# A change to a kernel

A Trainium2 kernel in raw Bass. Each change is traced through the code before it is run; then its result is given, and at the end why.

## The inputs

From the reference program:

~~~python
D_MODEL = 1024
BATCH = 1
SEQ = 512
DEPTH = 1
POOL_WINDOWS = (2, 4, 8, 16)
POOL_GROUPS = len(POOL_WINDOWS)
POOL_GROUP_DIM = D_MODEL // 16
POOL_WIDTH = POOL_GROUPS * POOL_GROUP_DIM
ATTN_PATTERNS = ((128, 1), (512, 4), (2048, 16))
N_ATTN_GROUPS = len(ATTN_PATTERNS)
HEAD_DIM = 64
HEADS_PER_GROUP = 4
N_ATTN_HEADS = N_ATTN_GROUPS * HEADS_PER_GROUP
ATTN_WIDTH = N_ATTN_HEADS * HEAD_DIM
ATTN_OUT_WIDTH = HEADS_PER_GROUP * HEAD_DIM
ROPE_THETA = 10000.0
BLOCK = 128
N_BRANCHES = 2
IN_WIDTH = POOL_WIDTH + 3 * ATTN_WIDTH + N_BRANCHES * D_MODEL
D_FF = ((8 * D_MODEL // 3 + 255) // 256) * 256
N_MOD = 9
EPS = 1e-6
DEPTH_2 = 2
N_MIXERS = 2
N_CONV_LAYERS = (DEPTH_2 + N_MIXERS - 1) // N_MIXERS
N_ATTN_LAYERS = DEPTH_2 // N_MIXERS
CONV_WIDTH = 3
N_HEADS = 16
KV_LATENT = 128
N_IDX_HEADS = 8
IDX_DIM = 64
TOPK_MAX = 256
Q_BLOCK = 128
ATTN_IN_WIDTH = N_HEADS * KV_LATENT + KV_LATENT + N_IDX_HEADS * IDX_DIM + IDX_DIM + N_IDX_HEADS
N_BUCKETS = 32
def setup_inputs(seed=0):
    out = dict(first_inputs(seed))
    for name, value in second_inputs(seed + 1).items():
        if name != "x":
            out[name + "_2"] = value
    return out
def setup_inputs(seed=0):
    import zlib
    import numpy as np
    out = dict(_drawn_inputs(seed))
    spreads = {}
    factors = {'g_norm_ffn1': 4.297,
     'g_norm_mix': 4.205,
     'pool_scale': 2.729,
     'g_norm_ffn2': 4.483,
     'kv_norm_g_2': 8.0,
     'kidx_ln_g_2': 8.0,
     'kidx_ln_b_2': 8.0,
     'router_bg_2': 6.78,
     'router_be_2': 8.0}
    for name, (base, spread) in spreads.items():
        noise = np.random.default_rng([zlib.crc32(name.encode()), seed]).standard_normal(out[name].shape)
        drawn = base * np.exp(spread * noise) if base else spread * noise
        out[name] = __import__('jax').numpy.asarray(drawn.astype(out[name].dtype))
    for name, factor in factors.items():
        out[name] = (out[name] * factor).astype(out[name].dtype)
    return out
~~~

## The kernel

This version passes the check below. Parts that the changes do not touch are left out, as marked.

~~~python
from contextlib import ExitStack
import numpy as np
import concourse.bass as bass
from concourse import mybir
F32 = mybir.dt.float32
I32 = mybir.dt.int32
U32 = mybir.dt.uint32
F32R = mybir.dt.float32r
ALU = mybir.AluOpType
ACT = mybir.ActivationFunctionType
AXX = mybir.AxisListType.X
P = 128
SEQ = 512
D = 1024
KT = D // P
TT = SEQ // P
# ... lines 17 to 29 left out
IDX_DIM = 64
LATENT = 128
# ... lines 32 to 34 left out
EXPERTS = 64
# ... lines 36 to 39 left out
LANES = 32
QUAD = 4
QUADS = EXPERTS // QUAD
MAX_TURNS = QUADS + PAIRS // LANES
# ... lines 44 to 58 left out
CC = {}
# ... lines 60 to 66 left out
def constants():
# ... lines 68 to 74 left out
    put("before", (p < q).astype(np.float32))
    put("count", np.broadcast_to(np.arange(2 * MAX_TURNS), (P, 2 * MAX_TURNS)))
    put("lane", np.broadcast_to(EXPERTS * (q % LANES) + q // LANES, (P, P)))
# ... lines 78 to 90 left out
    for tile in range(2):
        for half in range(2):
            w = 2 ** (1 + 2 * tile + half)
            at = CC["recip"] + tile * SEQ
            c[64 * half:64 * half + 64, at:at + SEQ] = (np.float32(1) / np.minimum(t + 1, w).astype(np.float32))[None]
# ... lines 96 to 103 left out
class Steps:
    def __init__(self, eng, sem):
        self.eng, self.sem, self.n = eng, sem, 0
    def did(self, ins):
        self.n += 1
        ins.then_inc(self.sem, 1)
    def wait(self):
        self.eng.wait_ge(self.sem, self.n)
def build(nc, A, out):
    with ExitStack() as ctx:
# ... lines 114 to 116 left out
        def sem(name):
            if name not in _sems:
                _sems[name] = ctx.enter_context(nc.semaphore(name))
            return _sems[name]
# ... lines 121 to 139 left out
        ones = sb("ones", [P, P])
        epsc = sb("epsc", [P, 3])
# ... lines 142 to 149 left out
        with nc.sbuf_tensor("arena", [P, 28544], F32) as arena, nc.sbuf_tensor("ring", [P, RING, CHUNK], F32) as ring:
# ... lines 151 to 153 left out
        bank = [ctx.enter_context(nc.psum_tensor(f"bank{i}", [P, 512], F32)) for i in range(8)]
        ident = keep[:, CC["ident"]:CC["ident"] + P]
        causal = keep[:, CC["causal"]:CC["causal"] + P]
        before = keep[:, CC["before"]:CC["before"] + P]
        counting = keep[:, CC["count"]:CC["count"] + 2 * MAX_TURNS]
        lane = keep[:, CC["lane"]:CC["lane"] + P]
        invf = keep[:, CC["invf"]:CC["invf"] + 1]
        def area(at, *shape):
            n = int(np.prod(shape))
            assert at + n <= 28544, (at, shape)
            v = arena[:, at:at + n]
# ... lines 165 to 169 left out
        def rounded(at, a, b):
            assert at + a * b <= 28544
            return parts[:, at:at + a * b].rearrange("p (a b) -> p a b", a=a)
# ... lines 173 to 182 left out
        UP = (rounded(12288, KT, SEQ), rounded(16384, KT, SEQ))
        UP_MIX = (rounded(4096, KT, SEQ), rounded(9728, KT, SEQ))
        WHI = rounded(20480, WBUF, CHUNK)
# ... lines 186 to 188 left out
        WHM = rounded(14432, 3, CHUNK)
        WHG = rounded(20576, 1, CHUNK)
        WHO = rounded(22624, 1, CHUNK)
        WHQ = rounded(2048, 3, CHUNK)
# ... lines 193 to 222 left out
        XTH = rounded(0, TT, D)
        XTL = rounded(12288, KT, SEQ)
        OH = rounded(20480, TT, P)
        OH32 = OH.bitcast(F32)
        EQ = area(20992, 2, TT, P)
        BEFORE = rounded(21504, 1, P)[:, 0]
        ONES = rounded(21632, 1, P)[:, 0]
# ... lines 230 to 236 stand in the diff
        OHT = rounded(26624, 1, SEQ)[:, 0]
        SA = area(27136, 2, P)
        HB = area(27392, 2, P)
        HM = area(27648, 2, P)
        PICK = area(27904, 8)
        NOW = area(27912, 8)
# ... lines 243 to 264 left out
        MASK = rounded(18944, 3, SEQ)
        CAUSAL = rounded(25088, 1, P)
        IDENT = rounded(25216, 1, P)
# ... lines 268 to 285 left out
        def tail_banks(t):
            at = (6, 0, 2, 4)[t]
            return bank[at], bank[at + 1]
# ... lines 289 to 347 left out
        for j in range(4):
            for which, at in enumerate((1024, 2048, 0)):
                stream_a.append((tall(A["conv_w_in"], at + 256 * j, 256), KT, 256,
# ... lines 351 to 379 left out
        for which in "ab":
# ... lines 381 to 391 left out
        for name, which, ns in [
                ("ffn0", "a", [ffn_at(0, c) + w for c in range(FT // 2) for w in range(2)]),
                ("ffn0_out", "a", range(first["ffn0_out"], first["ffn0_out"] + 12)),
                ("mix", "a", [mix_at[c] for c in (0, 1, 2, 3, 4, 5, 6, 8, 9)]),
                ("gates", "a", [mix_at[10 + g] for g in range(8)]),
                ("mix_out", "a", range(first["mix_out"], first["mix_out"] + 4)),
# ... lines 398 to 455 left out
        def landed(eng, which, n, more=0):
# ... lines 457 to 539 left out
        def _(pool):
# ... lines 541 to 570 left out
            st.wait()
# ... lines 572 to 579 left out
            st.wait()
            N = slice(16, 528)
            st.did(pool.tensor_tensor(PS2[:, :, N], PB[:, :, N], PB[:, :, 15:527], ALU.add))
            st.wait()
            st.did(pool.tensor_tensor(PS4[:, :, N], PS2[:, :, N], PS2[:, :, 14:526], ALU.add))
            st.wait()
            st.did(pool.tensor_tensor(PD[0:64, 0], PS2[0:64, 0, N], PRC[0:64, 0], ALU.mult))
            st.wait()
            st.did(pool.tensor_tensor(PD[64:P, 0], PS4[64:P, 0, N], PRC[64:P, 0], ALU.mult))
            st.wait()
            st.did(pool.tensor_tensor(PS2[:, 1, N], PS4[:, 1, N], PS4[:, 1, 12:524], ALU.add))
            st.wait()
            st.did(pool.tensor_tensor(PD[0:64, 1], PS2[0:64, 1, N], PRC[0:64, 1], ALU.mult))
            st.wait()
            st.did(pool.tensor_tensor(PS4[64:P, 1, N], PS2[64:P, 1, N], PS2[64:P, 1, 8:520], ALU.add))
            st.wait()
            st.did(pool.tensor_tensor(PD[64:P, 1], PS4[64:P, 1, N], PRC[64:P, 1], ALU.mult))
            st.wait()
            pool.tensor_tensor(PD, PD, PB[:, :, N], ALU.subtract).then_inc(sem("pool_d"), 1)
            for layer in range(2):
# ... lines 600 to 611 left out
                else:
# ... lines 613 to 629 left out
                    st.wait()
# ... lines 631 to 635 left out
        def _(act):
            st = Steps(act, sem("act_step"))
            A_ = nc.scalar.activation
            act.dma_start(par[:], A["params"]).then_inc(sem("par"), 16)
            act.dma_start(keep[:], A["consts"][:, 0:N_KEEP]).then_inc(sem("keep"), 16)
            def evac(dst, src, s):
                A_(dst, src, ACT.Copy).then_inc(sem(s), 1)
            act.wait_ge(sem("par"), 16)
            A_(csil[:], par[:, PC["c"]:PC["c"] + KT], ACT.Silu).then_inc(sem("csil"), 1)
            act.wait_ge(sem("x_in"), 16)
            for t in range(TT):
                st.did(A_(U[:, 2 * t:2 * t + 2], xtok[:, t].rearrange("p (a b) -> p a b", a=2), ACT.Square,
# ... lines 648 to 651 left out
            def weights_high(i, j=None, more=0):
# ... lines 653 to 658 left out
                A_(buf, ring[:, slots[which][n], 0:nk * cols], ACT.Copy).then_inc(sem("w_high"), 1)
            def tile_high(dst, src):
                A_(dst, src, ACT.Copy).then_inc(sem("t_high"), 1)
# ... lines 662 to 680 left out
            def squares(i, tiles):
                for k in tiles:
                    act.wait_ge(sem("h"), 8 * (i - 1) + k + 1)
                    A_(U[:, k], H[:, k], ACT.Square).then_inc(sem("squares"), 1)
            def norm(i, shift, split=False):
                if i == 0:
                    act.wait_ge(sem("pool_step"), 4)
                    st.wait()
                A_(small[:, 56:57], epsc[:, 0:1], ACT.Sqrt)
# ... lines 690 to 692 left out
                A_(small[:, 48:52], bank[0][:, 0:4] if i else small[:, 60:64], ACT.Sqrt, scale=1.0 / D,
                   bias=epsc[:, 0:1]).then_inc(sem("root"), 1)
# ... lines 695 to 700 left out
                for k in range(KT):
                    act.wait_ge(sem("normed"), 8 * i + k + 1)
                    if split:
                        A_(UP[0][:, k], U[:, k], ACT.Identity, bias=shift(k)).then_inc(sem("t_high"), 1)
                        continue
                    A_(U[:, k], U[:, k], ACT.Identity, bias=shift(k)).then_inc(sem("u"), 1)
# ... lines 707 to 712 left out
            def ffn(i):
                a, silu, base, s0 = sem("ffn_a"), sem("ffn_silu"), FT * i, split_at[f"ffn{i}"]
                def tile(j, r):
                    act.wait_ge(a, j + (base + 1))
                    dst = G[:, j] if isinstance(j, int) else G[:, bass.ds(j, 1)].rearrange("p a s -> p (a s)")
                    A_(dst, bank[2 * (r % 2)][:], ACT.Silu).then_inc(silu, 1)
# ... lines 719 to 737 left out
            def deviation(j, t):
                act.wait_ge(sem("mv"), 4 * j + t + 1)
                A_(SD[:, t:t + 1], MV[:, t, 1:2], ACT.Sqrt, bias=epsc[:, 1:2]).then_inc(sem("sd"), 1)
            def lifted(j, t):
                act.wait_ge(sem("lt"), 8 * j + 2 * t + 1)
                for k in range(4):
                    x = A_(U[:, k, P * t:P * t + P], turned_banks(j, t)[0][:, P * k:P * k + P], ACT.Identity,
                           scale=ln_col(j, "g", k), bias=ln_col(j, "b", k))
# ... lines 746 to 749 left out
            def normal(t):
                act.wait_ge(sem("nmr"), t + 1)
                for h in range(2):
                    x = A_(HT[:, t, 512 * h:512 * h + 512], tail_banks(t)[h][:], ACT.Identity, scale=RS[:, t:t + 1],
                           bias=NMR[:, t:t + 1])
                x.then_inc(sem("xn"), 1)
            def rounded_rows(t):
                act.wait_ge(sem("u_high"), 4 + t + 1)
                act.wait_ge(sem("u_low"), 4 + t + 1)
                A_(UQ[0][:, :, P * t:P * t + P], U[:, :, P * t:P * t + P], ACT.Copy).then_inc(sem("t_high"), 1)
            def layer_norm(j):
                A_(small[:, 56:57], epsc[:, 1:2], ACT.Sqrt)
# ... lines 762 to 774 left out
                if j < 3:
                    lifted(j, 3)
                if j == 1:
                    rounded_rows(2)
                    rounded_rows(3)
                if j in (0, 2):
# ... lines 781 to 788 stand in the diff
                       accum_out=RK[:, 68 + t:69 + t]).then_inc(sem("moe_ge"), 1)
                def residual_back(t):
                    act.wait_ge(sem("xt_low"), 4 * l + t + 1)
                    act.wait_ge(sem("resid_tp"), 4 * l + t + 1)
                    for h in range(2):
                        x = A_(HT[:, t, 512 * h:512 * h + 512], bank[RESID_BANKS[t][h]][:], ACT.Copy)
# ... lines 795 to 798 left out
                A_(RK[:, 76:80], RK[:, 72:76], ACT.Exp).then_inc(sem("moe_ge"), 1)
# ... lines 800 to 806 left out
                def rows_low(i):
                    act.wait_ge(sem("turn_xtp"), i * 2 + 1)
                    for k in range(4):
                        x = A_(XW[:, k], bank[2][:, P * k:P * k + P], ACT.Identity, scale=gpart[:, l, k:k + 1],
                               bias=gpart[:, 2 + l, k:k + 1])
                    x.then_inc(sem("turn_xw"), 1)
                def spread_back(i):
                    act.wait_ge(sem("turn_oht"), i + 1)
                    A_(WL, bank[3][:, 0:1], ACT.Copy).then_inc(sem("turn_wl"), 1)
                    evac(OHT, bank[2][:], "turn_back")
                def gate_part(i, p):
                    act.wait_ge(sem("turn_ab"), i * 2 + (p + 1))
                    A_(SA[:, p], bank[p][:, 0:P], ACT.Silu).then_inc(sem("turn_silu"), 1)
# ... lines 820 to 823 left out
                def weighted(i):
                    act.wait_ge(sem("turn_wl"), i + 1)
                    for h in range(2):
                        act.wait_ge(sem("turn_y"), i * 2 + (h + 1))
                        A_(YH[:, h], bank[4 + h][:], ACT.Copy, scale=WL).then_inc(sem("turn_yh"), 1)
# ... lines 829 to 838 left out
                i0 = first_turn(act, l)
                gathered(i0)
                rows_low(i0)
                one_turn(i0, True)
                act.wait_ge(sem("moe_plan"), l + 1)
                n = last_turn(act, l)
                with act.Fori(i0 + 1, n) as i:
# ... lines 846 to 853 left out
            A_(sinT, TB[:, 0], ACT.Sin).then_inc(sem("tables"), 1)
            A_(cosT, TB[:, 1], ACT.Sin).then_inc(sem("tables"), 1)
# ... lines 856 to 874 left out
            for k in range(2):
                act.wait_ge(sem("yp_mm"), k + 1)
                A_(YP[:, k], bank[6 + k][:], ACT.Copy, scale=col("pool_scale", k)).then_inc(sem("yp"), 1)
            def branch_gate(g):
                act.wait_ge(sem("mix_tile"), MIX + g + 1)
                A_(GT[:, g], bank[7][:], ACT.Sigmoid).then_inc(sem("mix_evac"), 1)
            def exponential(p):
                for s in range(2):
                    u = 2 * p + s
                    act.wait_ge(sem("att_max"), u + 1)
                    A_(S1[:, u % 4], S1[:, u % 4], ACT.Exp, bias=small[:, u:u + 1],
                       accum_out=small[:, 16 + u:17 + u]).then_inc(sem("att_e"), 1)
            def scaled(p):
                for s in range(2):
                    u = 2 * p + s
                    act.wait_ge(sem("att_ri"), u + 1)
                    A_(S1[:, u % 4], S1[:, u % 4], ACT.Copy, scale=small[:, 32 + u:33 + u]).then_inc(sem("att_p"), 1)
            def turned(p):
                act.wait_ge(sem("att_tp"), p + 1)
                act.wait_ge(sem("att_pv"), 2 * p)
                for s in range(2):
                    st.did(A_(PT1[:, s, 0:512], bank[4 + s][:], ACT.Copy))
                A_(PT1[:, :, 512:768], bank[6][:].rearrange("p (s n) -> p s n", s=2), ACT.Copy).then_inc(sem("att_pt"), 1)
# ... lines 898 to 917 left out
            norm(3, lambda k: epsc[:, 2:3], True)
# ... lines 919 to 945 left out
            A_(DS[:, 216:224], DS[:, 192:200], ACT.Sqrt).then_inc(sem("sdev"), 1)
# ... lines 947 to 951 left out
            def query(h):
                act.wait_ge(sem("dsa_q"), h + 1)
                A_(Q2[:, h], query_bank(h)[:], ACT.Copy, scale=-LATENT ** -0.5).then_inc(sem("q2"), 1)
# ... lines 955 to 961 left out
            for qb in range(1, TT):
                for h in range(IDX_HEADS):
# ... lines 964 to 966 left out
                    A_(IR[:, m % 2, 0:(qb + 1) * P], bank[m % 4][:, 0:(qb + 1) * P], ACT.Relu,
                       scale=IDX_DIM ** -0.5).then_inc(sem("idx_relu"), 1)
# ... lines 969 to 1004 left out
        def _(dve):
            st = Steps(dve, sem("dve_step"))
            TSc, STT, TTn = nc.vector.tensor_scalar, nc.vector.scalar_tensor_tensor, nc.vector.tensor_tensor
            def seq(ins):
                st.did(ins)
                st.wait()
# ... lines 1011 to 1030 left out
            def ada_mod(a, r, at=4):
# ... lines 1032 to 1036 left out
                TTn(dst, bank[at + r % 2][:, 0:2 * P:P], b, ALU.add).then_inc(sem("ada_mod"), 1)
# ... lines 1038 to 1051 left out
            def tile_low(m, pair, at, src):
                dve.wait_ge(sem("t_high"), m + 1)
                TTn(pair[1][:, at], src, pair[0][:, at].bitcast(F32), ALU.subtract).then_inc(sem("t_low"), 1)
            def out_low(name, kts, rhs, pair, first_half, presum=None, idle=None, half_at=None):
                n = 2 * -(-kts // 4)
                m = tiles_at[name]
                for q in range(n):
# ... lines 1059 to 1070 left out
                    if presum is not None and q == min(n // 2 + 2, n - 1):
# ... lines 1072 to 1074 left out
                        st.wait()
                        TTn(U[:, 0], U[:, 0], U[:, 2], ALU.add).then_inc(sem("presum"), 1)
            def roots(i):
                dve.wait_ge(sem("root"), i + 1)
                seq(nc.vector.reciprocal(small[:, 52:56], small[:, 48:52]))
                for t in range(TT):
                    TSc(diag[:, t], ident, small[:, 52 + t:53 + t], None, ALU.mult).then_inc(sem("diag"), 1)
# ... lines 1082 to 1100 left out
            def ffn(i):
# ... lines 1102 to 1129 left out
                if i == 0:
# ... lines 1131 to 1136 left out
                    st.wait()
# ... lines 1138 to 1150 left out
            def deep_add(j, t, half, src):
                n = 4 * j + (4 + t if half else t) + 1
                h = HT[:, t, 512 * half:512 * half + 512]
                STT(out=h, in0=h, scalar=ALPHA, in1=src, op0=ALU.mult, op1=ALU.add).then_inc(sem("ht"), 1)
                dve.wait_ge(sem("ht"), n)
                st.did(nc.vector.bn_stats(BNS[:, t, 6 * half:6 * half + 6], h))
            def moments(j, t):
                st.wait()
                nc.vector.bn_aggr(MV[:, t], BNS[:, t]).then_inc(sem("mv"), 1)
            def normal(j, t):
# ... lines 1161 to 1166 left out
                TSc(HT[:, t], HT[:, t], MV[:, t, 0:1], RS[:, t:t + 1], ALU.subtract, ALU.mult).then_inc(sem("xn"), 1)
# ... lines 1168 to 1184 left out
            def token_rest(j, t):
                dve.wait_ge(sem("xt"), 2 * j + t + 1)
                TTn(XTL[:, :, P * t:P * t + P], HT[:, t].rearrange("p (k a) -> p k a", k=KT),
                    XTH[:, t].rearrange("p (k a) -> p k a", k=KT).bitcast(F32), ALU.subtract).then_inc(sem("xt_low"), 1)
# ... lines 1189 to 1207 left out
            def angles():
# ... lines 1209 to 1225 left out
                TSc(ang, ang, top, -top, ALU.min, ALU.max).then_inc(sem("angles"), 1)
            st.did(nc.vector.memset(CZ, 0.0))
            st.wait()
            nc.vector.tensor_copy(CZ[:, :, 0:1], csil[:].unsqueeze(2)).then_inc(sem("ada_cz"), 1)
# ... lines 1230 to 1245 left out
            st.wait()
            for k in range(KT):
                STT(out=U[:, k], in0=H[:, k], scalar=gains[:, k:k + 1], in1=bank[6][:],
# ... lines 1249 to 1253 left out
            for k in range(KT):
                dve.wait_ge(sem("t_high"), tiles_at["ffn0"] + k + 1)
                STT(out=UP[1][:, k], in0=U[:, k], scalar=mod[:, k:k + 1], in1=UP[0][:, k].bitcast(F32),
# ... lines 1257 to 1270 left out
            for r in range(12):
# ... lines 1272 to 1285 left out
                st.wait()
# ... lines 1287 to 1290 left out
            st.wait()
            dve.wait_ge(sem("pool_d"), 1)
            dve.wait_ge(sem("yp"), 2)
            def masked(p):
# ... lines 1295 to 1298 left out
                for s in range(2):
# ... lines 1300 to 1302 left out
                    st.did(STT(out=S[:, 0:512], in0=lo[:], scalar=HEAD ** -0.5, in1=band[:, c],
                               op0=ALU.mult, op1=ALU.add))
                    st.did(STT(out=S[:, 512:640], in0=hi[:, 0:P], scalar=HEAD ** -0.5, in1=causal,
                               op0=ALU.mult, op1=ALU.add))
                    STT(out=S[:, 640:768], in0=hi[:, P:2 * P], scalar=HEAD ** -0.5, in1=mod4,
                        op0=ALU.mult, op1=ALU.add).then_inc(sem("att_s"), 1)
                for s in range(2):
                    u = 2 * p + s
                    st.wait()
# ... lines 1312 to 1335 left out
            for d in range(KT):
# ... lines 1337 to 1341 left out
                st.wait()
# ... lines 1343 to 1360 left out
            st.wait()
            for d in range(KT):
# ... lines 1363 to 1368 left out
                seq(TSc(cv, cu[:, 0:SEQ], col("conv_k", d), None, ALU.mult))
                seq(STT(out=cv, in0=cu[:, 1:SEQ + 1], scalar=col("conv_k", 8 + d), in1=cv, op0=ALU.mult, op1=ALU.add))
                seq(STT(out=cv, in0=cu[:, 2:SEQ + 2], scalar=col("conv_k", 16 + d), in1=cv, op0=ALU.mult, op1=ALU.add))
# ... lines 1372 to 1386 left out
            def moe(l):
# ... lines 1388 to 1390 left out
                best, first_of, best1, best2 = r[:, 0:4], r[:, 4:8], r[:, 8:12], r[:, 12:16]
                oh12, back = r[:, 20:52].rearrange("p (t e) -> p t e", t=TT), r[:, 52:60]
                negm, gden, dif, ex = r[:, 64:68], r[:, 68:72], r[:, 72:76], r[:, 76:80]
                w0, w1, d0, d1 = WT[:, 0:4], WT[:, 4:8], PICK[:, 0:4], PICK[:, 4:8]
                cnt, top4, turns, cum, ones16 = r[:, 144:208], r[:, 208:224], r[:, 224:240], r[:, 240:256], r[:, 256:272]
                whole = r[:, 272:288].bitcast(I32)
# ... lines 1397 to 1404 stand in the diff
                over_g = lambda v: v.unsqueeze(2).broadcast_to([P, TT, GROUPS, PER_GROUP])
                over_8 = lambda v: v.unsqueeze(2).broadcast_to([P, TT, 8])
                back4 = back.unsqueeze(1).broadcast_to([P, TT, 8])
                def leading(values, top, hot):
                    seq(TTn(tie, values, over_8(top), ALU.is_equal))
                    seq(TTn(tie, tie, back4, ALU.mult))
                    seq(nc.vector.tensor_reduce(first_of, tie, AXX, ALU.max))
# ... lines 1412 to 1417 stand in the diff
                        rbias[:, l].unsqueeze(1).broadcast_to([P, TT, 72]), ALU.add))
                groups, choice = LG[:, :, 0:GROUPS], LG[:, :, GROUPS:72]
                seq(nc.vector.tensor_reduce(best, groups, AXX, ALU.max))
                TSc(negm, best, -1.0, None, ALU.mult).then_inc(sem("moe_m"), 1)
                leading(groups, best, oh)
                seq(TTn(pairs(tmp), pairs(choice), over_e(oh), ALU.mult))
                seq(nc.vector.tensor_reduce(el, tmp.rearrange("p t (g e) -> p t e g", g=GROUPS), AXX, ALU.add))
                seq(nc.vector.tensor_reduce(best1, el, AXX, ALU.max))
                leading(el, best1, oh1)
                seq(STT(out=rest8, in0=oh1, scalar=TAKEN, in1=el, op0=ALU.mult, op1=ALU.add))
                seq(nc.vector.tensor_reduce(best2, rest8, AXX, ALU.max))
                leading(rest8, best2, oh2)
                seq(TTn(oh12, oh1, oh2, ALU.add))
                TTn(pairs(EA), over_e(oh), over_g(oh12), ALU.mult).then_inc(sem("moe_ea"), 1)
# ... lines 1432 to 1442 stand in the diff
                seq(nc.vector.tensor_reduce(d1, E1, AXX, ALU.add))
                made = sem("turn_made")
                lanes4 = lane.unsqueeze(1).broadcast_to([P, TT, P])
                over_lanes = lambda v: v.unsqueeze(2).broadcast_to([P, TT, P])
                def picked(i, now):
                    for j in range(2):
# ... lines 1449 to 1456 left out
                    TTn(WS, EQ[:, 0], EQ[:, 1], ALU.add).then_inc(sem("turn_ws"), 1)
                def rows_high(i):
                    dve.wait_ge(sem("turn_xtp"), i * 2 + 2)
                    for k in range(4, KT):
                        x = TSc(XW[:, k], bank[3][:, P * (k - 4):P * (k - 4) + P], gpart[:, l, k:k + 1],
                                gpart[:, 2 + l, k:k + 1], ALU.mult, ALU.add)
# ... lines 1463 to 1469 stand in the diff
                st.wait()
# ... lines 1471 to 1478 stand in the diff
                    st.did(nc.vector.tensor_copy(TURNED, cum[:, QUADS - 1:QUADS]))
                    st.did(TSc(plan[:, 0:1], cum[:, QUADS - 1:QUADS], 0.0, None, ALU.add))
                else:
                    seq(TSc(whole, cum, TURNED, None, ALU.add))
                ended = whole if l else cum
                st.did(TSc(plan[:, 1:2], ended[:, QUADS - 1:QUADS], 1.0, None, ALU.subtract))
                seq(TSc(FREED[:, 1:QUADS], ended[:, 0:QUADS - 1], 1.0, None, ALU.subtract))
                since = counting[:, 0:MAX_TURNS]
                of_layer = bass.ds(i0, MAX_TURNS) if l else slice(0, MAX_TURNS)
                seq(TTn(past, cum.unsqueeze(1).broadcast_to([P, MAX_TURNS, QUADS]),
                        since.unsqueeze(2).broadcast_to([P, MAX_TURNS, QUADS]), ALU.is_le))
                st.did(nc.vector.tensor_reduce(at_quad, past, AXX, ALU.add))
                st.wait()
                dve.wait_ge(sem("ln_vectors"), 32)
                rows_high(i0)
                seq(TTn(past, past, turns.unsqueeze(1).broadcast_to([P, MAX_TURNS, QUADS]), ALU.mult))
                seq(nc.vector.tensor_reduce(before_it, past, AXX, ALU.add))
                st.did(TSc(LANDS[:, of_layer], at_quad, 16.0, 16.0 + 16 * QUADS * l, ALU.mult, ALU.add))
                seq(TTn(before_it, since, before_it, ALU.subtract))
                seq(TSc(before_it, before_it, float(EXPERTS * LANES), None, ALU.mult))
                STT(out=BASE[:, of_layer], in0=at_quad, scalar=float(QUAD), in1=before_it, op0=ALU.mult, op1=ALU.add)\
                    .then_inc(sem("moe_plan"), 1)
                dve.wait_ge(sem("moe_plan"), l + 1)
                def next_picks(i):
                    dve.wait_ge(sem("turn_oht"), i)
                    b = BASE[:, i:i + 1] if isinstance(i, int) else BASE[:, bass.ds(i, 1)]
                    TSc(NOW, PICK, b, None, ALU.subtract).then_inc(sem("turn_now"), 1)
# ... lines 1506 to 1511 left out
                def rest(i):
                    for h in range(2):
                        dve.wait_ge(sem("turn_yh"), i * 2 + (h + 1))
                        STT(out=YL[:, h], in0=bank[4 + h][:], scalar=WL, in1=YH[:, h].bitcast(F32),
                            op0=ALU.mult, op1=ALU.subtract).then_inc(sem("turn_yl"), 1)
                def collect(i, start=False):
# ... lines 1518 to 1520 left out
                    for t in range(TT):
                        if start:
                            dve.wait_ge(sem("resid"), 8 * l + t + 1)
                        for h in range(2):
                            dve.wait_ge(sem("turn_f"), i * 8 + (2 * t + h + 1))
                            H_ = HT[:, t, 512 * h:512 * h + 512]
                            if start:
                                x = STT(out=H_, in0=H_, scalar=ALPHA, in1=bank[6 + h][:], op0=ALU.mult, op1=ALU.add)
# ... lines 1529 to 1539 left out
                one_turn(i0, True)
                collect(i0, True)
                n = last_turn(dve, l)
                with dve.Fori(i0 + 1, n) as i:
# ... lines 1544 to 1563 left out
            TSc(VB[0:HEADS2, 0:512], bank[4][0:HEADS2, :], -1.0, None, ALU.mult).then_inc(sem("vb"), 1)
            TSc(VB[0:HEADS2, 512:640], bank[5][0:HEADS2, 0:P], -1.0, None, ALU.mult).then_inc(sem("vb"), 1)
# ... lines 1566 to 1569 left out
            for t in range(TT):
                at = 200 * (t % 2)
                st.did(nc.vector.tensor_copy(CKV[:, t], bank[6 + t // 2][:, at:at + LATENT]))
            st.wait()
# ... lines 1574 to 1576 left out
            seq(TSc(DS[:, 192:196], DS[:, 192:196], 1.0 / LATENT, RMS_EPS, ALU.mult, ALU.add))
            for t in range(TT):
                at = 200 * (t % 2) + LATENT
                st.did(nc.vector.tensor_copy(KI[:, t, 0:64], bank[6 + t // 2][:, at:at + 64]))
                st.did(TSc(W8[:, t], bank[6 + t // 2][:, at + 64:at + 72], IDX_HEADS ** -0.5, None, ALU.mult))
            st.wait()
            for t in range(TT):
                st.did(nc.vector.tensor_reduce(DS[:, 200 + t:201 + t], KI[:, t, 0:64], AXX, ALU.add))
            st.wait()
            seq(TSc(DS[:, 200:204], DS[:, 200:204], 1.0 / IDX_DIM, None, ALU.mult))
            for t in range(TT):
                st.did(TSc(KI[:, t, 0:64], KI[:, t, 0:64], DS[:, 200 + t:201 + t], None, ALU.subtract))
            st.wait()
# ... lines 1590 to 1592 left out
            seq(TSc(DS[:, 196:200], DS[:, 196:200], 1.0 / IDX_DIM, LN_EPS, ALU.mult, ALU.add))
# ... lines 1594 to 1597 left out
            for t in range(TT):
                STT(out=CKV[:, t], in0=CKV[:, t], scalar=DS[:, 208 + t:209 + t], in1=kvg[:],
                    op0=ALU.mult, op1=ALU.mult).then_inc(sem("ckv"), 1)
            for t in range(TT):
                st.did(STT(out=KI[:, t, 0:64], in0=KI[:, t, 0:64], scalar=DS[:, 212 + t:213 + t], in1=lng[:],
                           op0=ALU.mult, op1=ALU.mult))
            st.wait()
            for t in range(TT):
                st.did(TTn(KI[:, t, 64:128], KI[:, t, 0:64], lnb[:], ALU.add))
            st.wait()
# ... lines 1608 to 1611 left out
            for qb in range(1, TT):
                n = (qb + 1) * P
                acc = SM[:, qb - 1, 0:n]
                for h in range(IDX_HEADS):
                    dve.wait_ge(sem("idx_relu"), m + 1)
                    w = W8[:, qb, h:h + 1]
                    if h == 0:
                        TSc(acc, IR[:, m % 2, 0:n], w, None, ALU.mult).then_inc(sem("idx_acc"), 1)
                    else:
                        STT(out=acc, in0=IR[:, m % 2, 0:n], scalar=w, in1=acc, op0=ALU.mult, op1=ALU.add)\
# ... lines 1622 to 1625 left out
            st.wait()
            for r in range(TOPK // 8):
# ... lines 1628 to 1632 left out
                st.wait()
# ... lines 1634 to 1636 left out
                st.wait()
            TSc(CAUSAL[:, 0], causal, -1.0, None, ALU.mult).then_inc(sem("mask"), 1)
# ... lines 1639 to 1645 left out
            for i in range(len(units) + 8):
                if i < len(units):
# ... lines 1648 to 1650 left out
                    dve.wait_ge(sem("att_mm"), ATT["mm"] + i + 1)
# ... lines 1652 to 1682 left out
        def _(pe):
            mm, tp = nc.tensor.matmul, nc.tensor.transpose
# ... lines 1685 to 1693 left out
            def ada_rows(a):
# ... lines 1695 to 1698 left out
                for half in range(2):
                    for k in range(2):
                        at = 32 * ((2 * half + 2 * a + k) % 4)
# ... lines 1702 to 1788 left out
            def outproj(name, kts, x, norm_no=None):
                i, t = split_at[name], tiles_at[name]
                n = -(-kts // 4)
                def product(half, c, k, d):
                    q = half * n + c
                    at = 4 * (q % 2) + k - 4 * c
# ... lines 1795 to 1819 left out
            def token_output(name, kts, x, turn, logits):
                i, tl, n = split_at[name], tiles_at[name], kts // 4
                def product(half, c, k, t):
                    q = half * n + c
                    at = out_slot(name, q) + k - 4 * c
# ... lines 1825 to 1861 left out
            def logits_of(l, t):
                pe.wait_ge(sem("u_low"), 8 * l + t + 1)
                pe.wait_ge(sem("u_high"), 8 * l + t + 1)
                for k in range(KT):
                    x = mm(bank[0][:, 72 * t:72 * t + 72], U[:, k, P * t:P * t + P], rw[:, l, k],
# ... lines 1867 to 1870 left out
            def rot(r):
# ... lines 1872 to 1877 left out
                mm(bank[4 + r % 2][:], rotm, src, start=True, stop=True).then_inc(sem("rot"), 1)
            landed(pe, "a", mix_at[7])
            w = chunk("a", mix_at[7])
            for k in range(KT):
                pe.wait_ge(sem("u"), k + 1)
                for t in range(TT):
                    x = mm(bank[t][:, 0:256], U[:, k, P * t:P * t + P], w[:, k, :], start=(k == 0), stop=(k == KT - 1))
# ... lines 1885 to 1888 left out
            for m in range(4, MIX):
# ... lines 1890 to 1898 left out
                else:
# ... lines 1900 to 1902 left out
                    for k in range(KT):
                        w = [v[:, at:at + 2, 256 * k:256 * k + 256] for v, at in ((WHM, 1), (ring_low, lo))]
                        for n, (a, b) in enumerate(((UM[0], w[0]), (UM[0], w[1]), (UM[1], w[0]))):
                            x = mm(bank[m % 4][:].rearrange("p (g n) -> p g n", g=2), a[:, k, t:SEQ:CLASSES], b,
# ... lines 1907 to 1914 left out
            for k in range(2):
                mm(bank[6 + k][:], wpool[:, k], PD[:, k], start=True, stop=True).then_inc(sem("yp_mm"), 1)
            def scores(p):
                hp, c = p // CLASSES, p % CLASSES
                pe.wait_ge(sem("att_s"), 2 * p)
                for g in range(3):
                    for s in range(2):
# ... lines 1922 to 1924 left out
                        x = mm(dst, Q[R, 2 * g + hp, c:SEQ:CLASSES], keys, start=True, stop=True)
# ... lines 1926 to 1943 left out
            def values(p):
                hp, c = p // CLASSES, p % CLASSES
                pe.wait_ge(sem("att_pt"), p + 1)
                for j in range(6):
                    v = V[:, 0, j] if j < 4 else V[:, j - 3, c]
                    for s in range(2):
                        h = 2 * hp + s
                        x = mm(bank[4][64 * s:64 * s + 64, 0:P], v[:, 64 * h:64 * h + 64], PT1[:, s, P * j:P * j + P],
# ... lines 1952 to 1972 left out
            for d in range(KT):
# ... lines 1974 to 1977 left out
                for b, y in enumerate((YP, YA)):
                    for k in range(2):
                        x = mm(bank[4 + (2 * d + b) % 4][:], chunk("a", n + b)[:, k, P * d:P * d + P], y[:, k],
# ... lines 1981 to 2020 left out
            token_output("conv_out", KT, UP, lambda t: turn_tokens(0, t), lambda t: logits_of(0, t))
            def moe(l):
                def residual_back(t):
                    for h in range(2):
                        for k in range(4):
                            x = tp(bank[RESID_BANKS[t][h]][:, P * k:P * k + P], U[:, 4 * h + k, P * t:P * t + P], ident)
# ... lines 2027 to 2050 stand in the diff
                        x.then_inc(sem("turn_g"), 1)
                def rows(i):
                    pe.wait_ge(sem("turn_xg"), i * 2 + 2)
                    for h in range(2):
                        for k in range(4):
                            x = tp(bank[2 + h][:, P * k:P * k + P], XG[:, 4 * h + k:4 * h + k + KT * (P - 1) + 1:KT], ident)
                        x.then_inc(sem("turn_xtp"), 1)
                def back(i):
# ... lines 2059 to 2061 left out
                    for t in range(TT):
                        x = mm(bank[3][:, 0:1], WS[:, t], ones[:, 0:1], start=(t == 0), stop=(t == TT - 1))
                    x.then_inc(sem("turn_oht"), 1)
                def up(i, p, landed16):
# ... lines 2066 to 2068 left out
                    for k in range(KT):
                        for e in range(2):
                            for f in range(2):
                                c0 = D_EXP * k + f
                                lanes_at = LANES * (2 * e + f)
                                x = mm(bank[p][lanes_at:lanes_at + LANES, 0:2 * P].rearrange("p (w n) -> p w n", w=2),
                                       XW[:, k, LANES * (2 * p + e):LANES * (2 * p + e) + LANES],
# ... lines 2076 to 2082 left out
                def down(i, landed16):
# ... lines 2084 to 2088 left out
                    for h in range(2):
                        for f in range(2):
                            for e in range(QUAD):
                                x = mm(bank[4 + h][LANES * e:LANES * e + LANES, :],
                                       HM[:, e // 2, 64 * (e % 2) + LANES * f:64 * (e % 2) + LANES * f + LANES],
                                       W2[e][:, f, 512 * h:512 * h + 512], start=(f == 0), stop=(f == 1))
                        x.then_inc(sem("turn_y"), 1)
                def scatter(i, t, h, at):
                    for j, part in enumerate((YH, YL)):
                        x = mm(bank[at][:], OHT[:, P * t:P * t + P], part[:, h], start=(j == 0), stop=(j == 1))
# ... lines 2099 to 2105 left out
                def one_turn(i, landed16):
                    hidden_rows(i, landed16)
                    gather(i + 1)
                    turn(i)
                    rows(i + 1)
                    down(i, landed16)
                    pe.wait_ge(sem("turn_back"), i + 1)
                    for t in range(TT):
                        for h in range(2):
                            if t == 0:
                                pe.wait_ge(sem("turn_yl"), i * 2 + (h + 1))
# ... lines 2117 to 2127 stand in the diff
                one_turn(i0, landed)
                pe.wait_ge(sem("moe_plan"), l + 1)
                n = last_turn(pe, l)
                with pe.Fori(i0 + 1, n) as i:
                    one_turn(i, pe.value_load(LANDS[0:1, bass.ds(i, 1)], min_val=landed, max_val=16 * QUADS * (l + 1)))
                landed = 16 * QUADS * (l + 1)
                def residual_in(t):
                    for h in range(2):
                        mm(tail_banks(t)[h][:], ident, HT[:, t, 512 * h:512 * h + 512], start=True, stop=False)
                def last_scatter(t, h):
                    for j, part in enumerate((YH, YL)):
                        x = mm(tail_banks(t)[h][:], OHT[:, P * t:P * t + P], part[:, h], start=False, stop=(j == 1))
# ... lines 2140 to 2167 left out
            def latent(t):
# ... lines 2169 to 2172 left out
                at = 200 * (t % 2)
                for k in range(KT):
                    x = mm(bank[6 + t // 2][:, at:at + 200], U[:, k, P * t:P * t + P], chunk("b", 0)[:, k],
# ... lines 2176 to 2179 left out
            mm(bank[4][0:HEADS2, :], RB[0:BUCKETS], BKT[0:BUCKETS, 0:512], start=True, stop=True)
            mm(bank[5][0:HEADS2, 0:P], RB[0:BUCKETS], BKT[0:BUCKETS, 512:640], start=True, stop=True)\
# ... lines 2182 to 2184 left out
            for c in range(2):
                i = split_at["dsa_qi"] + c
                w = both(i)
                for n in range(2):
                    pe.wait_ge(*((sem("w_high"), i + 1), (sem("w_low"), i + 1))[n])
                    for j in range(2):
                        for k in range(KT):
                            mm(bank[2 * c + j][:], w[n][:, k, P * j:P * j + P], UQ[0][:, k], start=(k == n == 0), stop=False)
            for t in range(TT):
                pe.wait_ge(sem("t_low"), tiles_at["dsa_q"] + t + 1)
            for b in range(4):
                w = both(split_at["dsa_qi"] + b // 2)[0]
                for k in range(KT):
                    x = mm(bank[b][:], w[:, k, P * (b % 2):P * (b % 2) + P], UQ[1][:, k], start=False, stop=(k == KT - 1))
# ... lines 2199 to 2203 left out
            for j in range(2):
                for k in range(KT):
                    for n in range(2):
                        mm(query_bank(j)[:], w[n][:, k, P * j:P * j + P], UQ[0][:, k], start=(k == n == 0), stop=False)
            for j in range(2):
                for k in range(KT):
                    x = mm(query_bank(j)[:], w[0][:, k, P * j:P * j + P], UQ[1][:, k], start=False, stop=(k == KT - 1))
# ... lines 2211 to 2223 left out
            for qb in range(1, TT):
                for h in range(IDX_HEADS):
# ... lines 2226 to 2231 left out
                    mm(bank[m % 4][:, 0:n], QI[R, h // 2, P * qb:P * qb + P], KIT[R, 0:n], start=True, stop=True)\
# ... lines 2233 to 2244 left out
            def logits(u):
# ... lines 2246 to 2249 left out
                mm(bank[u % 2][:, 0:n], Q2[:, h, qb * P:qb * P + P], CKVT[:, 0:n], start=True, stop=False)
                mm(bank[u % 2][:, 0:n], IDENT[:, 0], MASK[:, qb - 1, 0:n] if qb else CAUSAL[:, 0], start=False, stop=True)\
# ... lines 2252 to 2260 left out
            for i in range(len(units) + 7):
# ... lines 2262 to 2272 left out
                if i >= 7 and g < 16 and j <= units[4 * g][0]:
# ... lines 2274 to 2279 left out
                    x = mm(bank[4 + g % 2][:], CKV[:, j], PT4[:, g % 2, j], start=(j == 0), stop=(j == qb))
# ... lines 2281 to 2315 left out
~~~

## The check

Each version is built for the chip and then run in the instruction-level simulator with its race detector on. The run must end, and the outputs must be finite and agree with the reference within bounds. A version can fail by a data race, a semaphore race, a deadlock, NaN or inf, wrong values, a read of memory that it has not written, or a refusal by the build. The simulator fills memory that was never written with NaN and refuses most reads of bytes that still belong to an earlier tile. The race detector takes semaphore waits and drains, with what follows from them, as order. Queue order serves between TensorE's matmuls and transposes, except in the row-tile case below; on another engine it does not order a compute instruction's write after an earlier compute instruction's read, whatever the distance. It also counts as data races, when nothing orders them, two engines on one PSUM bank and 32-partition quadrant, reads included; two matmuls from different row tiles of one tiling mode into one bank and quadrant; and two Pool instructions in which different Q7 cores both read or both write the same 16 partitions, the cores being counted from each operand's start partition. A wait on an engine's compute instruction covers its earlier compute instructions. Most reads of SBUF or PSUM bytes last written under another tensor's name are refused, padding included.

## Change 1, to the kernel above

~~~diff
--- before.py
+++ after.py
@@ -230,7 +230,9 @@
         WS = area(22016, TT, P)
         XW = area(22528, KT, P)
         RK = area(23552, 2048)
-        EA = rounded(23552 + 1024, TT, 64)
+        EAZ = rounded(23552 + 832, 7, 64)
+        EA = EAZ[:, 3:7]
+        NUMBER = rounded(21760, 1, EXPERTS)[:, 0]
         YH = rounded(23552, 2, 512)
         YL = rounded(24576, 2, 512)
         XG = area(25600, D)
@@ -781,8 +783,9 @@
                     rounded_tokens(j, 2)
                     rounded_tokens(j, 3)
             def moe(l):
-                A_(BEFORE, before, ACT.Copy).then_inc(sem("moe_ge"), 1)
-                A_(ONES, ones[:], ACT.Copy).then_inc(sem("moe_ge"), 1)
+                A_(ONES, ones[:], ACT.Copy, scale=float(EXPERTS)).then_inc(sem("moe_ge"), 1)
+                A_(NUMBER, counting[:, 0:EXPERTS], ACT.Copy, scale=1.0 / (P * EXPERTS)).then_inc(sem("moe_ge"), 1)
+                A_(BEFORE, before, ACT.Copy, scale=float(EXPERTS)).then_inc(sem("moe_ge"), 1)
                 act.wait_ge(sem("moe_m"), 2 * l + 1)
                 for t in range(TT):
                     A_(RK[:, 96 + 8 * t:104 + 8 * t], LG[:, t, 0:GROUPS], ACT.Exp, bias=RK[:, 64 + t:65 + t],
@@ -1397,8 +1400,7 @@
                 at_quad, before_it = r[:, 528:528 + MAX_TURNS], r[:, 624:624 + MAX_TURNS]
                 el, oh, tie, oh1, oh2, rest8 = [r[:, at:at + 32].rearrange("p (t e) -> p t e", t=TT)
                                                 for at in (336, 368, 400, 432, 464, 496)]
-                E0, E1, RN, tmp = [r[:, at:at + 256].rearrange("p (t n) -> p t n", t=TT)
-                                   for at in (528, 1792, 1280, 1536)]
+                E0, E1, tmp = [r[:, at:at + 256].rearrange("p (t n) -> p t n", t=TT) for at in (528, 1792, 1536)]
                 past = r[:, 1280:1280 + MAX_TURNS * QUADS].rearrange("p (i q) -> p i q", i=MAX_TURNS)
                 pairs = lambda v: v.rearrange("p t (g e) -> p t g e", g=GROUPS)
                 over_e = lambda v: v.unsqueeze(3).broadcast_to([P, TT, GROUPS, PER_GROUP])
@@ -1412,6 +1414,8 @@
                     seq(TTn(hot, back4, over_8(first_of), ALU.is_equal))
                 st.did(TSc(back, counting[:, 0:8], -1.0, 8.0, ALU.mult, ALU.add))
                 st.did(nc.vector.memset(ones16, 1.0))
+                st.did(nc.vector.tensor_copy(EAZ[:, 0:3], epsc[:, 2:3].unsqueeze(2).broadcast_to([P, 3, 64])))
+                token_rest(2 * l, 2)
                 dve.wait_ge(sem("moe_logits"), 4 * l + 4)
                 st.wait()
                 seq(TTn(LG, bank[0][:, 0:4 * 72].rearrange("p (t n) -> p t n", t=TT),
@@ -1432,11 +1436,9 @@
                 TTn(dif, best2, best1, ALU.subtract).then_inc(sem("moe_m"), 1)
                 st.did(TTn(pairs(E0), over_e(oh), over_g(oh1), ALU.mult))
                 st.did(TTn(pairs(E1), over_e(oh), over_g(oh2), ALU.mult))
-                token_rest(2 * l, 2)
-                token_rest(2 * l, 3)
+                st.wait()
                 dve.wait_ge(sem("moe_rank"), l + 1)
-                seq(STT(out=RN, in0=bank[5][:, 0:256].rearrange("p (t n) -> p t n", t=TT), scalar=float(EXPERTS),
-                        in1=counting[:, 0:EXPERTS].unsqueeze(1).broadcast_to([P, TT, 64]), op0=ALU.mult, op1=ALU.add))
+                RN = bank[5][:, 0:256].rearrange("p (t n) -> p t n", t=TT)
                 st.did(TTn(tmp, E0, RN, ALU.mult))
                 seq(TTn(E1, E1, RN, ALU.mult))
                 st.did(nc.vector.tensor_reduce(d0, tmp, AXX, ALU.add))
@@ -1463,7 +1465,8 @@
                     x.then_inc(sem("turn_xwh"), 1)
                 i0 = first_turn(dve, l)
                 picked(i0, PICK)
-                dve.wait_ge(sem("moe_ge"), 7 * l + 7)
+                token_rest(2 * l, 3)
+                dve.wait_ge(sem("moe_ge"), 8 * l + 8)
                 seq(STT(out=w0, in0=ex, scalar=1.0, in1=gden, op0=ALU.add, op1=ALU.mult))
                 seq(nc.vector.reciprocal(w0, w0))
                 seq(TTn(w1, w0, ex, ALU.mult))
@@ -1471,8 +1474,8 @@
                 pick_weights(i0)
                 seq(nc.vector.tensor_copy(cnt, bank[5][:, 256:320]))
                 seq(nc.vector.tensor_reduce(top4, cnt.rearrange("p (q e) -> p q e", e=QUAD), AXX, ALU.max))
-                seq(TSc(whole, top4, float(LANES - 1), None, ALU.add))
-                seq(TSc(whole, whole, 5, None, ALU.arith_shift_right))
+                seq(TSc(whole, top4, float(EXPERTS * (LANES - 1)), None, ALU.add))
+                seq(TSc(whole, whole, 11, None, ALU.arith_shift_right))
                 seq(TSc(turns, whole, 1.0, None, ALU.max))
                 seq(nc.vector.tensor_tensor_scan(cum, ones16, turns, 0.0, ALU.mult, ALU.add))
                 if l == 0:
@@ -2027,24 +2030,25 @@
                     x.then_inc(sem("resid_tp"), 1)
                 residual_back(0)
                 residual_back(1)
-                pe.wait_ge(sem("moe_ge"), 7 * l + 2)
+                pe.wait_ge(sem("moe_ge"), 8 * l + 3)
+                counts = bank[5][:, 0:320].rearrange("p (t n) -> p t n", n=EXPERTS)
+                mm(counts, ONES, NUMBER.unsqueeze(1).broadcast_to([P, 5, EXPERTS]), start=True, stop=False)
                 pe.wait_ge(sem("moe_ea"), l + 1)
-                for t in range(TT):
-                    for j in range(t + 1):
-                        mm(bank[5][:, 64 * t:64 * t + 64], BEFORE if j == t else ONES, EA[:, j],
-                           start=(j == 0), stop=(j == t))
+                mm(counts[:, 0:4], BEFORE, EA, start=False, stop=False)
                 for j in range(TT):
-                    x = mm(bank[5][:, 256:320], ONES, EA[:, j], start=(j == 0), stop=(j == 3))
+                    x = mm(counts[:, 1:5], ONES, EAZ[:, 3 - j:7 - j], start=False, stop=(j == 3))
                 x.then_inc(sem("moe_rank"), 1)
                 residual_back(2)
                 pe.wait_ge(sem("resid"), 8 * l + 1)
                 residual_back(3)
-                def gather(i):
+                def gather(i, first_=False):
                     pe.wait_ge(sem("turn_oh"), i + 1)
                     if l or not isinstance(i, int) or i:
                         pe.wait_ge(sem("turn_back"), i)
                     for h in range(2):
                         for t in range(TT):
+                            if first_ and h == 0:
+                                pe.wait_ge(sem("xt_low"), 4 * l + t + 1)
                             mm(bank[2 + h][:], OH[:, t], XTH[:, t, 512 * h:512 * h + 512], start=(t == 0), stop=False)
                             x = mm(bank[2 + h][:].rearrange("p (k a) -> p k a", k=4), OH[:, t],
                                    XTL[:, 4 * h:4 * h + 4, P * t:P * t + P], start=False, stop=(t == TT - 1))
@@ -2117,11 +2121,9 @@
                             if l or not isinstance(i, int) or t:
                                 pe.wait_ge(sem(f"turn_add{h}"), i * 4 + t)
                             scatter(i, t, h, 6 + h)
-                for t in range(TT):
-                    pe.wait_ge(sem("xt_low"), 4 * l + t + 1)
                 i0 = first_turn(pe, l)
                 pe.wait_ge(sem("resid"), 8 * l + 2)
-                gather(i0)
+                gather(i0, True)
                 rows(i0)
                 pe.wait_ge(sem("resid"), 8 * l + 4)
                 landed = 16 * (QUADS * l + 1)
~~~

### Trace

1. Hunks in order.
 - Views: `EAZ` covers arena words 24384 to 24832, with `EA` as its slots 3 to 6. `NUMBER` is words 21760 to 21824.
 - ACT: `ONES` and `BEFORE` are scaled by 64, and a third write makes `NUMBER`. `moe_ge` rises by one more per layer.
 - DVE views: the SBUF copy `RN` (RK words 1280 to 1536) goes away.
 - DVE start: a write to `EAZ[:, 0:3]`, and `token_rest(2 * l, 2)` ahead of the `moe_logits` wait.
 - DVE rank: `RN` becomes a view of bank 5, with an explicit `st.wait()`.
 - DVE after `picked`: `token_rest(2 * l, 3)`, and the wait 8l+8.
 - DVE turns: constant 64*31 and shift 11.
 - PE: one accumulation over bank 5 columns 0 to 320; the `xt_low` waits move into `gather(i0, True)`.

2. Views. 23552+832 = 24384, and slot 3 starts at 24384+192 = 24576, which is the old `EA` address 23552+1024. Slots 0 to 2 take RK words 832 to 1024. Do printed RK views touch them? `E0` ends at 528+256 = 784, `before_it` starts at 624 and `past` starts at 1280. None does. `NUMBER` starts where `ONES` ends (21632+128 = 21760) and stops before `WS` at 22016. It lies inside `EQ` (20992 to 22016), in the half that already holds `BEFORE` and `ONES`. The place of `LG` and of views in omitted lines is not printed.

3. `EQ` against `NUMBER`: can DVE overwrite it while PE reads it? `picked(i0, PICK)` stands after `dve.wait_ge(sem("moe_rank"), l + 1)`, and that increment is on the last bank 5 matmul. PE matmuls complete in order by the Trainium skill's TensorE page, so the read is over. In layer 1, ACT writes `NUMBER` beside `BEFORE` in the same half of `EQ`, after the same layer-norm waits. The first DVE instruction that could touch those bytes again is the one just covered.

4. Zeros. `epsc[:, 2:3]` is [P,1]; unsqueezed it is [P,1,1] and broadcasts to [P,3,64], the shape of `EAZ[:, 0:3]`. `norm(3, lambda k: epsc[:, 2:3], True)` adds that column as a shift where no shift is meant, consistent with zero; its memset is omitted. The output is a rounded view, written by DVE from SBUF, which is legal. PE first reads it after `moe_ea`, incremented by a later DVE instruction after several `st.wait()` calls. The earlier contents are chunk 1 of `WHI` or `YH`. The neighbouring write `TSc(back, ...)` at RK word 52 hits the same chunk and the same `YH[:, 0:2]` span in the same place of the queue, so PE's old reads are behind both only through earlier waits: DVE has added every token's output and passed the layer norm. The later ACT write of `YH` waits on `turn_y`, from PE matmuls behind the rank group.

5. ACT counts. Per layer: ONES, NUMBER, BEFORE, four exponentials, and `A_(RK[:, 76:80] ...)`, making 8. PE waits 8l+3, covering all three operands; DVE waits 8l+8. With l=1 these are 11 and 16, matching 8+3 and 8+8. `counting` has 96 columns, so 0:64 is in range, and it is in `keep` next to `before`.

6. PE accumulation in bank 5. `counts` is 320 fp32 columns, below 512. The first matmul has start=True over all five slots, so every column's bit is set, and the rest add. Its value is 128 * 64 * e/8192 = e in each slot, with each product exact. Then `counts[:, 0:4]` gains 64 * BEFORE·EA. For j, slot u+1 gains 64 * ONES·EAZ[3-j+u], which is EA[u-j], or zero if u<j. Trip j=0: slots 1..4 gain EA[0..3]. Trip j=1: slot 1 gains zero and slots 2..4 gain EA[0..2]. Trip j=3: only slot 4 gains EA[0]. Thus slot t holds tiles 0..t-1 and slot 4 holds all four, as the old loops made. Columns 0 to 64 never see stop=True. The PSUM page says that on hardware `last_mm` has no observable effect, and that hardware allows a synchronised read in the middle of a group.

7. Bank 5 is now first written before the `moe_ea` wait. Could another engine still read it? `tail_banks(3)` is banks 4 and 5, and `turned_banks` is unseen. `logits_of(l, 3)` earlier on PE waits `u_low` and `u_high` at 8l+4, so token writes into `U` from the turned banks are finished. The DVE adds that feed them are older. ACT's part is also behind `moe_ge` 8l+3, since `lifted(j, 3)` precedes `moe(l)` on its queue. `RESID_BANKS` is not printed. The before version's ACT copies of tiles 0 and 1 were not ordered against its bank 5 matmuls by any printed wait, so nothing printed shows the move adding an overlap.

8. DVE reads PSUM. `TTn(tmp, E0, RN, ALU.mult)` has one PSUM input and one SBUF input, within the one-PSUM-input rule. E0 and E1 were issued with `st.did`, and the new `st.wait()` replaces what the removed `seq` gave. `moe_rank` orders PE's writes. The old value 64*rank+e equals the new PSUM value. `cnt` reads bank 5 later still, so its release by `down` is later than both new reads.

9. Turns. `cnt` = 64c+e, e below 64, so the maximum in a quad keeps the largest c. (64c+e+1984)>>11 = floor((64(c+31)+e)/2048) = floor((c+31)/32), because e cannot cross a multiple of 64. c=0, e=63: 2047>>11 = 0, raised to 1. c=1: 2048>>11 = 1. c=32, e=63: 4095>>11 = 1. c=33: 4096 gives 2. The same results as before, in exact integers.

10. `token_rest(2l, 2)` waits `xt` 4l+3, raised by ACT before `moe(l)` from `rounded_tokens(j, 2)`, so it needs nothing DVE issues later in moe. Order of `xt_low` remains 0,1,2,3, so each threshold still names its tile.

11. `token_rest(2l, 3)` comes late. Does a cycle appear? ACT `residual_back(3)` waits `xt_low` 4l+4 before overwriting `HT[:, 3]`, so no race on HT. DVE reaches the increment after `moe_rank` and `picked(i0, PICK)`. PE reaches `moe_rank` after `residual_back(0)`, `residual_back(1)`, `moe_ge` 8l+3 and `moe_ea`, none of which needs tile 3's copy. PE's later wait `resid` 8l+1 needs only `xt_low` 4l+1, and 8l+2 only 4l+2. DVE waits 8l+8 after giving the increment, so ACT may be stuck at tile 3 until then and is released. Any wait inside `picked` is omitted.

12. `gather(i0, True)`: h=0 waits 4l+1, +2, +3, +4 ahead of the reads of `XTH[:, t]` and `XTL` columns P*t. `token_rest` itself waited on `xt`, so XTH's writer is covered as well. h=1 and later `gather(i + 1)` calls follow on the same queue. The removed loop had no other user: `wait resid 8l+2`, `turn_oh` and `turn_back` stay.

13. Weighing. Values, shapes and counts agree, and no cycle is found. The riskiest access is the early start=True write of bank 5, closed by `pe.wait_ge(sem("u_low"), 8 * l + t + 1)` with `u_high` in `logits_of`, together with the `moe_ge` wait. What remains is an unseen buffer in words 21760 to 21824 or 24384 to 24576. The version is expected to pass.

Verdict before the run: it passes the check (chance of passing: 86 in 100).

### Result

The version passed the check. It also gave the right result on a Trainium2 chip.

## Why change 1 passed

A near version failed with a data race:

~~~text
RaceCondition: Single-core race (core 0)
READ(arena) without proper synchronization with prior op WRITE(arena) which is DVE instruction #939, but this READ is only synchronized with DVE instructions through #937.
Prior Instruction I-4611 : DVE TensorTensor out=[dt.float32@arena_set+24080:[[28544, 128], [1, 256]]] in=[dt.float32@arena_set+23920:[[28544, 128], [1, 32], [0, 8]], dt.float32@arena_set+23984:[[28544, 128], [8, 4], [0, 8], [1, 8]]] op=AluOpType.mult  update:S[dve_step]++1
[cut]
~~~

From that version to this one:

~~~diff
--- before.py
+++ after.py
@@ -1437,4 +1437,5 @@
                 st.did(TTn(pairs(E0), over_e(oh), over_g(oh1), ALU.mult))
                 st.did(TTn(pairs(E1), over_e(oh), over_g(oh2), ALU.mult))
+                st.wait()
                 dve.wait_ge(sem("moe_rank"), l + 1)
                 RN = bank[5][:, 0:256].rearrange("p (t n) -> p t n", t=TT)
~~~

The place most easily broken is the removal of the `seq(STT(out=RN, ...))`. `E0` and `E1` are written with `st.did`, which only increments `dve_step`. The old `seq` called `st.wait()` after writing `RN`, so it also covered `E0` and `E1` before `TTn(tmp, E0, RN, ALU.mult)` read them. Now `RN` is a view of bank 5, and that wait would have gone with the copy. The added `st.wait()` keeps it.

The near version lacks only that line. Its message names the earlier write at arena word 24080, which is 23552 + 528, the start of `E0`. Its inputs at 23920 and 23984 are `oh` (368) and `oh1` (432). The write is DVE instruction #939, while the read is synchronized only through #937. The reader is cut from the message; it is likely `TTn(tmp, E0, RN, ALU.mult)`. `dve.wait_ge(sem("moe_rank"), l + 1)` cannot help there: PE reaches it after `moe_ea`, and DVE increments `moe_ea` before it writes `E0`.

The deciding rule comes from the check and the message: order on DVE needs a wait or an explicit drain. The Trainium skill's VectorE page agrees that the DRAIN does not make a same-engine read-after-write safe. What the near version would return on a chip is not run.

The trace in hindsight. The forecast was right. Step 8 decided it: "the new `st.wait()` replaces what the removed `seq` gave". Step 13 ranked the early bank 5 write as the riskiest access, while the near run shows the wait of step 8 was indispensable. Steps 2, 4, 7, 10 and 11 rested partly on left-out lines: the place of `LG`, the memset of `epsc`, `RESID_BANKS`, the increments of `xt`, and the body of `picked`. Step 5's 96 columns need `PAIRS`, which is not printed. The passing run settles for the simulator that bank 5, `EAZ` and `NUMBER` meet no reported race and that the later `token_rest(2 * l, 3)` makes no cycle.

To carry over. When an instruction issued through a helper that also waits is removed, list every earlier instruction of that engine that its wait covered, and check that a wait or an explicit drain still stands before that engine's first later read or overwrite of what each wrote, and before its first overwrite of what each read.
